# A change to a kernel

A Trainium2 kernel in Tile. Each change is traced through the code before it is run; then its result is given, and at the end why.

## The inputs

From the reference program:

~~~python
D_MODEL = 2048
BATCH = 1
SEQ = 512
DEPTH = 1
DEC_BATCH = 8
DEC_SEQ = 8
PAST_LEN = 4096
PAGE_SIZE = 128
HEAD_DIM = 128
C_A = D_MODEL // 2
C_B = D_MODEL - C_A
H_A = C_A // HEAD_DIM
H_B = C_B // HEAD_DIM
CONV_A = 31
CHUNK = 128
FFN_CONV = 3
D_FF = ((8 * D_MODEL // 3 + 255) // 256) * 256
D_PLE = 256
EPS = 1e-6
kernel_name = "hybrid_conformer_gmlp_decoder_step"
_drawn_inputs = setup_inputs
def setup_inputs(seed: int = 0) -> dict:
    key = jax.random.key(seed)
    ks = jax.random.split(key, 32)
    f32 = jnp.float32
    nrm = lambda k, shp, s: jax.random.normal(k, shp, f32) * s
    return {
        "x_prompt": nrm(ks[0], (BATCH, SEQ, D_MODEL), 1.0),
        "x_sample": nrm(ks[1], (DEC_BATCH, DEC_SEQ, D_MODEL), 1.0),
        "p_prompt": nrm(ks[2], (DEPTH, BATCH, SEQ, D_PLE), 1.0),
        "p_sample": nrm(ks[3], (DEPTH, DEC_BATCH, DEC_SEQ, D_PLE), 1.0),
        "state_conv_a": nrm(ks[4], (DEPTH, DEC_BATCH, CONV_A - 1, C_A), 0.5),
        "state_ffn_conv": nrm(ks[5], (DEPTH, DEC_BATCH, FFN_CONV - 1, 2 * D_FF), 1.0),
        "g_mix": 1.0 + nrm(ks[6], (DEPTH, D_MODEL), 0.1),
        "w_in": nrm(ks[7], (DEPTH, D_MODEL, 2 * C_A + 2 * C_B), D_MODEL ** -0.5),
        "w_dw_a": nrm(ks[8], (DEPTH, CONV_A, C_A), CONV_A ** -0.5),
        "b_dw_a": nrm(ks[9], (DEPTH, C_A), 0.02),
        "g_ln_a": 1.0 + nrm(ks[10], (DEPTH, C_A), 0.1),
        "b_ln_a": nrm(ks[11], (DEPTH, C_A), 0.02),
        "g_ln_v": 1.0 + nrm(ks[12], (DEPTH, C_B), 0.1),
        "b_ln_v": nrm(ks[13], (DEPTH, C_B), 0.02),
        "w_s": nrm(ks[14], (DEPTH, H_B, CHUNK, CHUNK), CHUNK ** -0.5),
        "b_s": nrm(ks[15], (DEPTH, H_B, CHUNK), 0.02),
        "w_out": nrm(ks[16], (DEPTH, C_A + C_B, D_MODEL), (C_A + C_B) ** -0.5),
        "g_ffn": 1.0 + nrm(ks[17], (DEPTH, D_MODEL), 0.1),
        "w_up": nrm(ks[18], (DEPTH, D_MODEL, 2 * D_FF), D_MODEL ** -0.5),
        "w_dw_f": nrm(ks[19], (DEPTH, FFN_CONV, 2 * D_FF), FFN_CONV ** -0.5),
        "b_dw_f": nrm(ks[20], (DEPTH, 2 * D_FF), 0.02),
        "w_down": nrm(ks[21], (DEPTH, D_FF, D_MODEL), D_FF ** -0.5),
        "g_ple": 1.0 + nrm(ks[22], (DEPTH, D_MODEL), 0.1),
        "w_ple_gate": nrm(ks[23], (DEPTH, D_MODEL, D_MODEL), D_MODEL ** -0.5),
        "w_ple_proj": nrm(ks[24], (DEPTH, D_PLE, D_MODEL), D_PLE ** -0.5),
        "g_final": 1.0 + nrm(ks[25], (D_MODEL,), 0.1),
    }
def setup_inputs(seed=0):
    import zlib
    import numpy as np
    out = dict(_drawn_inputs(seed))
    spreads = {}
    factors = {'b_dw_a': 3.487,
     'b_ln_a': 6.928,
     'b_ln_v': 2.774,
     'b_s': 5.907,
     'b_dw_f': 4.402,
     'g_ple': 3.654}
    for name, (base, spread) in spreads.items():
        noise = np.random.default_rng([zlib.crc32(name.encode()), seed]).standard_normal(out[name].shape)
        drawn = base * np.exp(spread * noise) if base else spread * noise
        out[name] = __import__('jax').numpy.asarray(drawn.astype(out[name].dtype))
    for name, factor in factors.items():
        out[name] = (out[name] * factor).astype(out[name].dtype)
    return out
~~~

## The kernel

This version passes the check below.

~~~python
from collections import deque
from contextlib import ExitStack
import concourse.bass as bass
import concourse.tile as tile
from concourse import mybir
from concourse._compat import with_exitstack
F32 = mybir.dt.float32
F32R = mybir.dt.float32r
AF = mybir.ActivationFunctionType
ALU = mybir.AluOpType
PSUM = bass.MemoryType.PSUM
P = 128
D = 2048
KT = D // P
SEQ = 512
DB, DS = 8, 8
HT = 288
TOK = 2 * HT
NA = 8
NB = 8
TAPS = 31
HIST = TAPS - 1
DFF = 5632
NF = DFF // P
DPLE = 256
EPS = 1e-6
EXT = DB * (2 + DS) + 2 + SEQ
RATE1, RATE2 = 1.6, 2.2
LAST = [14, 15]
LATE = [4, 5, 6, 7]
CHUNKS = [6, 6, 6, 6, 5, 5, 5, 5]
VEC = {}
_n = 0
for _name, _w in (("g_mix", KT), ("w_dw_a", NA * TAPS), ("b_dw_a", NA), ("g_ln_a", NA), ("b_ln_a", NA),
                  ("g_ffn", KT), ("w_dw_f", 2 * NF * 3), ("b_dw_f", 2 * NF), ("g_ple", KT), ("g_final", KT)):
    VEC[_name] = _n
    _n += _w
NVEC = _n
UNIT = 8
SUB = 4
def plan():
    groups = []
    def add(phase, w, outs, ks):
        groups.append((phase, [(w, m) for m in outs], list(ks)))
    ks = range(KT)
    def gate(i):
        return NA + i
    def val(i):
        return i
    def vee(j):
        return 3 * NA + j
    def you(j):
        return 2 * NA + j
    add("mix", "w_in", [gate(0), val(0), gate(1)], ks)
    add("mix", "w_in", [val(1)], ks)
    for i in range(2, NA):
        add("mix", "w_in", [vee(i - 2)], ks)
        add("mix", "w_in", [you(i - 2)], ks)
        add("mix", "w_in", [gate(i)], ks)
        add("mix", "w_in", [val(i)], ks)
    add("mix", "w_in", [vee(NB - 2)], ks)
    add("mix", "w_in", [you(NB - 2)], ks)
    add("mix", "w_in", [vee(NB - 1), you(NB - 1)], ks)
    early = [k for k in range(KT) if k not in LATE]
    add("out", "w_out", [0, 1, 2], early)
    for m in range(3, KT):
        add("out", "w_out", [m], early)
    add("out2", "w_out", [0, 1, 2], LATE)
    for m in range(3, KT):
        add("out2", "w_out", [m], LATE)
    j0 = 0
    for c, n in enumerate(CHUNKS):
        js = list(range(j0, j0 + n))
        j0 += n
        ups = [x for j in js for x in (j, NF + j)]
        if c == 0:
            add("up", "w_up", ups[:3], [k for k in early if k < KT - 1] + LATE + [KT - 1])
            ups = ups[3:]
        for m in ups:
            add("up", "w_up", [m], ks)
        add("down", "w_down", [0, 1, 2], js)
        for m in range(3, KT):
            add("down", "w_down", [m], js)
    add("ple", "w_ple_gate", [0, 1, 2], ks)
    for m in range(3):
        add("ple", "w_ple_proj", [m], range(DPLE // P))
    for m in range(3, KT):
        add("ple", "w_ple_proj", [m], range(DPLE // P))
        if m not in LAST:
            add("ple", "w_ple_gate", [m], ks)
    for m in LAST:
        add("tail", "w_ple_gate", [m], ks)
    return groups
def weight_order():
    return [(w, k, m) for _, outs, ks in plan() for k in ks for w, m in outs]
@with_exitstack
def trunk_kernel(ctx: ExitStack, tc: tile.TileContext, A, O):
    nc = tc.nc
    groups = plan()
    order = weight_order()
    n_w = len(order)
    assert n_w % UNIT == 0
    pool = ctx.enter_context(tc.tile_pool(name="sb", bufs=1))
    psum = ctx.enter_context(tc.tile_pool(name="ps", bufs=1, space=PSUM))
    def tl(shape, tag, name, bufs=1, dt=F32):
        return pool.tile(shape, dt, tag=tag, name=name, bufs=bufs)
    def tmp(name, shape=(P, 2, HT)):
        return tl(list(shape), "t", name, bufs=6)
    raws, parts = {}, {}
    def load_unit(u):
        if u in raws or u * UNIT >= n_w:
            return
        t = tl([P, UNIT * P], "raw", f"raw{u}", bufs=3)
        if u == 0:
            nc.sync.dma_start(t[:, : SUB * P], A["wstream"][u][:, : SUB * P])
            nc.sync.dma_start(t[:, SUB * P :], A["wstream"][u][:, SUB * P :])
        else:
            nc.sync.dma_start(t, A["wstream"][u])
        raws[u] = t
    def split_sub(s):
        if s in parts or s * SUB >= n_w:
            return
        u = s * SUB // UNIT
        load_unit(u)
        load_unit(u + 1)
        load_unit(u + 2)
        o = (s * SUB % UNIT) * P
        raw = raws[u][:, o : o + SUB * P]
        spare = s - (n_w // SUB - 4)
        if spare < 0:
            h = tl([P, SUB * P], "wh", f"wh{s}", bufs=4, dt=F32R)
            l = tl([P, SUB * P], "wl", f"wl{s}", bufs=4, dt=F32R)
        else:
            h = tl([P, SUB * P], f"hd{4 + 2 * spare}", f"wh{s}", dt=F32R)
            l = tl([P, SUB * P], f"hd{5 + 2 * spare}", f"wl{s}", dt=F32R)
        nc.scalar.activation(h, raw, AF.Copy)
        nc.vector.tensor_tensor(out=l, in0=raw, in1=h.bitcast(F32), op=ALU.subtract)
        parts[s] = (h, l)
    def weights(i):
        s, o = i // SUB, (i % SUB) * P
        for a in range(s, s + (4 if i >= 12 else 2)):
            split_sub(a)
        h, l = parts[s]
        return h[:, o : o + P], l[:, o : o + P]
    vec = tl([P, NVEC - KT], "vec", "vec")
    vec0 = tl([P, KT], "vec0", "vec0")
    nc.scalar.dma_start(vec0, A["vecs"][:, :KT])
    def v(name, i):
        if name == "g_mix":
            return vec0[:, i : i + 1]
        c = VEC[name] + i - KT
        return vec[:, c : c + 1]
    xh, xl = {}, {}
    def split_in(k, src, scale):
        h = tl([P, 2, HT], f"xh{k}", f"xh{k}", dt=F32R)
        l = tl([P, 2, HT], f"xl{k}", f"xl{k}", dt=F32R)
        if scale is None:
            nc.scalar.activation(h, src, AF.Copy)
            nc.vector.tensor_tensor(out=l, in0=src, in1=h.bitcast(F32), op=ALU.subtract)
        else:
            nc.scalar.activation(h, src, AF.Copy, scale=scale)
            nc.vector.scalar_tensor_tensor(out=l, in0=src, scalar=scale, in1=h.bitcast(F32),
                                           op0=ALU.mult, op1=ALU.subtract)
        xh[k], xl[k] = h, l
    ss = {}
    def add_square(src, first):
        if first:
            ss["t"] = tl([P, 2, HT], "ssq", "ssq")
            nc.scalar.activation(ss["t"], src, AF.Square)
        else:
            q = tmp("sq")
            nc.scalar.activation(q, src, AF.Square)
            nc.vector.tensor_tensor(out=ss["t"], in0=ss["t"], in1=q, op=ALU.add)
    def misc(shape, name):
        return psum.tile(shape, F32, tag="misc", name=name, bufs=2)
    def rms():
        r = tl([P, 2, HT], "r", "r")
        for h in range(2):
            ps = misc([P, HT], "rps")
            nc.tensor.matmul(ps, ones_d, ss["t"][:, h, :], start=True, stop=True)
            nc.scalar.activation(r[:, h, :], ps, AF.Sqrt, bias=eps_t)
            nc.vector.reciprocal(r[:, h, :], r[:, h, :])
        return r
    warm = tl([P, 1], "early", "warm", bufs=2)
    nc.vector.memset(warm, 1.0)
    nc.scalar.activation(warm, warm, AF.Square)
    x0 = []
    for k in range(KT):
        x0.append(tl([P, 2, HT], f"res{k}", f"x0_{k}"))
        nc.sync.dma_start(x0[k], A["xT"][k])
        if k < 3:
            load_unit(k)
    nc.sync.dma_start(vec, A["vecs"][:, KT:])
    ones_d = tl([P, P], "ones_d", "ones_d")
    nc.gpsimd.memset(ones_d, 1.0 / D)
    eps_t = tl([P, 1], "eps", "eps_t")
    nc.gpsimd.memset(eps_t, EPS)
    ones_h = tl([P, P], "ones_h", "ones_h")
    nc.gpsimd.memset(ones_h, 1.0 / P)
    ones_r = tl([P, P], "ones_r", "ones_r", dt=F32R)
    nc.scalar.activation(ones_r, ones_h, AF.Copy)
    cen = tl([P, P], "cen", "cen")
    nc.gpsimd.memset(cen, -1.0 / P)
    nc.gpsimd.affine_select(out=cen, in_=cen, pattern=[[-1, P]], compare_op=ALU.not_equal,
                            fill=1.0 - 1.0 / P, base=0, channel_multiplier=1)
    cen_r = tl([P, P], "cen_r", "cen_r", dt=F32R)
    nc.scalar.activation(cen_r, cen, AF.Copy)
    wsT, rows = [], {}
    def load_mixing():
        for q in range(2):
            t = tl([P, 4, P], f"hd{q}", f"wsT{q}")
            nc.sync.dma_start(t, A["wsT"][:, 4 * q : 4 * q + 4, :])
            nc.gpsimd.affine_select(out=t, in_=t, pattern=[[0, 4], [1, P]], compare_op=ALU.is_ge,
                                    fill=0.0, base=0, channel_multiplier=-1)
            wsT.append(t)
        wsb = tl([DB * DS, NB, DB * DS], "hd2", "wsb")
        nc.gpsimd.memset(wsb, 0.0)
        for b in range(DB):
            nc.sync.dma_start(wsb[b * DS : (b + 1) * DS, :, b * DS : (b + 1) * DS], A["wsT"][0:DS, :, 0:DS])
        nc.gpsimd.affine_select(out=wsb, in_=wsb, pattern=[[0, NB], [1, DB * DS]], compare_op=ALU.is_ge,
                                fill=0.0, base=0, channel_multiplier=-1)
        wsT.append(wsb)
        for n, (name, tag) in enumerate((("b_s", 3), ("g_ln_v", 5), ("b_ln_v", 7))):
            rows[name] = []
            for q in range(2):
                t = tl([P, 4, P], f"hd{tag + q}", f"{name}{q}")
                nc.sync.dma_start(t, A[name][4 * q : 4 * q + 4, :].rearrange("(o h) c -> o h c", o=1)
                                    .to_broadcast([P, 4, P]))
                rows[name].append(t)
    def row(name, h):
        return rows[name][h // 4][:, h % 4, :]
    todo, urgent = deque(), deque()
    state = {"credit": 0.0, "rate": 0.0}
    def deal():
        state["credit"] += state["rate"]
        while (urgent or todo) and state["credit"] > 0:
            cost, f = (urgent or todo).popleft()
            f()
            state["credit"] -= cost
        if not (urgent or todo):
            state["credit"] = min(state["credit"], 0.0)
    def flush():
        while urgent or todo:
            (urgent or todo).popleft()[1]()
    def halves(ap):
        return ap.rearrange("p (a b) -> p a b", a=2)
    def seqs(ap):
        return ap.rearrange("p a (b c) -> p a b c", c=DS)
    res, mix = {}, {}
    held = {}
    r = {}
    def gate_done(i, z):
        g = tmp(f"ag{i}")
        nc.vector.tensor_tensor(out=g, in0=z, in1=r["t"], op=ALU.mult)
        nc.scalar.activation(g, g, AF.Sigmoid)
        nc.vector.tensor_tensor(out=g, in0=g, in1=r["t"], op=ALU.mult)
        held["gate", i] = g
    def val_done(i, acc):
        g = held.pop(("gate", i))
        ep = tl([P, HIST + SEQ], f"hd{9 + i % 3}", f"ep{i}")
        es = tl([P, DB, HIST + DS], "es", f"es{i}", bufs=3)
        nc.gpsimd.memset(ep[:, :HIST], 0.0)
        nc.gpsimd.dma_start(es[:, :, :HIST], A["histA"][i])
        nc.vector.tensor_tensor(out=halves(ep[:, HIST:]), in0=acc[:, :, :256], in1=g[:, :, :256], op=ALU.mult)
        nc.vector.tensor_tensor(out=es[:, :, HIST:].rearrange("p (a b) c -> p a b c", a=2),
                                in0=seqs(acc[:, :, 256:HT]), in1=seqs(g[:, :, 256:HT]), op=ALU.mult)
        nc.gpsimd.dma_start(O["conv_a_prompt"][i], ep[:, SEQ:])
        nc.gpsimd.dma_start(O["conv_a_sample"][i], es[:, :, DS:])
        conv_a(i, ep, es)
    def conv_a(i, ep, es):
        box = {}
        def tap(k):
            w = v("w_dw_a", i * TAPS + k)
            if k == 0:
                box["c"] = tl([P, 2, HT], "cv", f"cv{i}", bufs=2)
                cp, cs = box["c"][:, :, :256], box["c"][:, :, 256:HT]
                b = v("b_dw_a", i)
                tc.keep_in_program_order(nc.vector.tensor_scalar(
                    out=cp, in0=halves(ep[:, :SEQ]), scalar1=w, scalar2=b, op0=ALU.mult, op1=ALU.add))
                tc.keep_in_program_order(nc.vector.tensor_scalar(
                    out=seqs(cs), in0=es[:, :, :DS].rearrange("p (a b) c -> p a b c", a=2),
                    scalar1=w, scalar2=b, op0=ALU.mult, op1=ALU.add))
                return
            cp, cs = box["c"][:, :, :256], box["c"][:, :, 256:HT]
            tc.keep_in_program_order(nc.vector.scalar_tensor_tensor(
                out=cp, in0=halves(ep[:, k : k + SEQ]), scalar=w, in1=cp, op0=ALU.mult, op1=ALU.add))
            tc.keep_in_program_order(nc.vector.scalar_tensor_tensor(
                out=seqs(cs), in0=es[:, :, k : k + DS].rearrange("p (a b) c -> p a b c", a=2),
                scalar=w, in1=seqs(cs), op0=ALU.mult, op1=ALU.add))
        def scratch(n, name, dt=F32):
            return tl([P, 2, HT], f"hd{5 + n}" if i in LATE else f"res{LATE[n]}", f"{name}{i}", dt=dt)
        def parts_of(src):
            h, l = scratch(0, "lnh", F32R), scratch(1, "lnl", F32R)
            nc.scalar.activation(h, src, AF.Copy)
            nc.vector.tensor_tensor(out=l, in0=src, in1=h.bitcast(F32), op=ALU.subtract)
            box["parts"] = (h, l)
        def summed(w, h, name):
            ps = misc([P, HT], name)
            for n in range(2):
                nc.tensor.matmul(ps, w, box["parts"][n][:, h, :], start=n == 0, stop=n == 1)
            return ps
        def centre():
            box["cc"] = scratch(2, "lnc")
            for h in range(2):
                nc.scalar.activation(box["cc"][:, h, :], summed(cen_r, h, "cen"), AF.Copy)
        def square():
            box["q"] = scratch(3, "lnq")
            nc.scalar.activation(box["q"], box["cc"], AF.Square)
            parts_of(box["q"])
        def spread():
            box["s"] = scratch(3, "lns")
            for h in range(2):
                nc.scalar.activation(box["s"][:, h, :], summed(ones_r, h, "var"), AF.Sqrt, bias=eps_t)
        def norm(h):
            x, f = box["cc"][:, h, :], box["s"][:, h, :]
            nc.vector.reciprocal(f, f)
            nc.vector.tensor_tensor(out=x, in0=x, in1=f, op=ALU.mult)
        def fin():
            m = tl([P, 2, HT], f"hd{LATE.index(i)}" if i in LATE else f"res{i}", f"mix{i}")
            nc.scalar.activation(m, box["cc"], AF.Silu, bias=v("b_ln_a", i), scale=v("g_ln_a", i))
            mix[i] = m
        for k in range(TAPS):
            todo.append((0.74, lambda k=k: tap(k)))
        todo.append((1.5, lambda: parts_of(box["c"])))
        todo.append((1.0, centre))
        todo.append((1.5, square))
        todo.append((1.0, spread))
        todo.append((2.2, lambda: norm(0)))
        todo.append((2.2, lambda: norm(1)))
        todo.append((0.1, fin))
    def vee_done(j, acc):
        g = tmp(f"gv{j}")
        nc.vector.tensor_tensor(out=g, in0=acc[:, :, :HT], in1=r["t"], op=ALU.mult)
        gv = tmp(f"gw{j}", (P, TOK))
        nc.scalar.activation(halves(gv[:, :SEQ]), g[:, :, :256], AF.Gelu_apprx_tanh)
        nc.scalar.activation(halves(gv[:, SEQ:]), g[:, :, 256:], AF.Gelu_apprx_tanh)
        box = {}
        def norm():
            ps = misc([P, 4, P], "vps")
            pq = misc([DB * DS, P], "vpq")
            for c in range(4):
                nc.tensor.matmul(ps[:, c, :], gv[:, c * P : (c + 1) * P], cen, start=True, stop=True)
            nc.tensor.matmul(pq, gv[:, SEQ:], cen, start=True, stop=True)
            s = tl([P, 8], "vs", f"vs{j}", bufs=2)
            junk = tl([P, HT], "q", "junk", bufs=2)
            for c in range(4):
                nc.scalar.activation(junk[:, :P], ps[:, c, :], AF.Square, accum_out=s[:, c : c + 1])
            nc.scalar.activation(junk[: DB * DS, :P], pq, AF.Square, accum_out=s[: DB * DS, 4:5])
            for a in (s[:, :4], s[: DB * DS, 4:5]):
                nc.scalar.activation(a, a, AF.Sqrt, bias=eps_t[: a.shape[0]], scale=1.0 / P)
                nc.vector.reciprocal(a, a)
            vn = tl([P, 5, P], "vn", f"vn{j}", bufs=2)
            for c in range(4):
                nc.vector.scalar_tensor_tensor(out=vn[:, c, :], in0=ps[:, c, :], scalar=s[:, c : c + 1],
                                               in1=row("g_ln_v", j), op0=ALU.mult, op1=ALU.mult)
            vs = vn[: DB * DS, 4, :]
            nc.vector.scalar_tensor_tensor(out=vs, in0=pq, scalar=s[: DB * DS, 4:5],
                                           in1=row("g_ln_v", j)[: DB * DS], op0=ALU.mult, op1=ALU.mult)
            nc.vector.tensor_tensor(out=vn[:, :4, :], in0=vn[:, :4, :],
                                    in1=row("b_ln_v", j).unsqueeze(1).to_broadcast([P, 4, P]), op=ALU.add)
            nc.vector.tensor_tensor(out=vs, in0=vs, in1=row("b_ln_v", j)[: DB * DS], op=ALU.add)
            nc.gpsimd.dma_start(O["chunk_v_prompt"][:, j * P : (j + 1) * P], vn[:, 3, :])
            nc.gpsimd.dma_start(O["chunk_v_sample"][:, j * P : (j + 1) * P], vs)
            box["vn"] = vn
        held["vee", j] = (box, norm)
        urgent.append((2.5, norm))
    def you_done(j, acc):
        g = tmp(f"gu{j}")
        nc.vector.tensor_tensor(out=g, in0=acc[:, :, :HT], in1=r["t"], op=ALU.mult)
        nc.scalar.activation(g, g, AF.Gelu_apprx_tanh)
        box, _ = held.pop(("vee", j))
        def mixing():
            vn = box["vn"]
            ps = misc([P, 4, P], "mps")
            pq = misc([P, DB * DS], "mpq")
            for c in range(4):
                nc.tensor.matmul(ps[:, c, :], vn[:, c, :], wsT[j // 4][:, j % 4, :], start=True, stop=True)
            nc.tensor.matmul(pq, vn[: DB * DS, 4, :], wsT[2][:, j, :], start=True, stop=True)
            t = tmp(f"tm{j}")
            b = row("b_s", j)
            nc.vector.tensor_tensor(out=t[:, :, :256].rearrange("p a (b c) -> p a b c", c=P),
                                    in0=ps.rearrange("p (a b) c -> p a b c", a=2),
                                    in1=b.unsqueeze(1).unsqueeze(1).to_broadcast([P, 2, 2, P]), op=ALU.add)
            nc.vector.tensor_tensor(out=seqs(t[:, :, 256:HT]), in0=pq.rearrange("p (a b c) -> p a b c", a=2, c=DS),
                                    in1=b[:, :DS].unsqueeze(1).unsqueeze(1).to_broadcast([P, 2, 4, DS]), op=ALU.add)
            m = tl([P, 2, HT], f"res{NA + j}", f"mix{NA + j}")
            nc.vector.tensor_tensor(out=m, in0=t, in1=g, op=ALU.mult)
            mix[NA + j] = m
        urgent.append((2.1, mixing))
    hid = {}
    up = {}
    chunk = {}
    def up_done(m, acc):
        j = m % NF
        s = chunk["at"][m]
        e = tl([P, EXT], "t", f"ue{m}", bufs=6)
        nc.scalar.activation(e[:, :90].rearrange("p (b c) -> p b c", c=10)[:, :, :2], chunk["hist"][:, s], AF.Copy)
        es = e[:, :80].rearrange("p (a b c) -> p a b c", a=2, c=10)
        nc.vector.tensor_tensor(out=halves(e[:, 82:]), in0=acc[:, :, :256], in1=r["t"][:, :, :256], op=ALU.mult)
        nc.vector.tensor_tensor(out=es[:, :, :, 2:], in0=seqs(acc[:, :, 256:HT]),
                                in1=seqs(r["t"][:, :, 256:HT]), op=ALU.mult)
        nc.scalar.activation(chunk["last"][:, s, :8, :], e[:, :80].rearrange("p (b c) -> p b c", c=10)[:, :, 8:], AF.Copy)
        nc.scalar.activation(chunk["last"][:, s, 8, :], e[:, EXT - 2 :], AF.Copy)
        c = tl([P, EXT - 2], "t", f"uc{m}", bufs=6)
        nc.scalar.activation(c, e[:, 2:], AF.Identity, bias=v("b_dw_f", m), scale=v("w_dw_f", 3 * m + 2))
        for k in (1, 0):
            nc.vector.scalar_tensor_tensor(out=c, in0=e[:, k : k + EXT - 2], scalar=v("w_dw_f", 3 * m + k),
                                           in1=c, op0=ALU.mult, op1=ALU.add)
        if m < NF:
            nc.scalar.activation(c, c, AF.Silu)
            up[j] = c
            return
        g = up.pop(j)
        p = tmp(f"hp{j}")
        nc.vector.tensor_tensor(out=p[:, :, :256], in0=halves(g[:, 80:]), in1=halves(c[:, 80:]), op=ALU.mult)
        cut = lambda a: a[:, :80].rearrange("p (a b c) -> p a b c", a=2, c=10)[:, :, :, :DS]
        nc.vector.tensor_tensor(out=seqs(p[:, :, 256:]), in0=cut(g), in1=cut(c), op=ALU.mult)
        slot = chunk["slot"][j]
        h = tl([P, 2, HT], f"hd{2 * slot}", f"hh{j}", dt=F32R)
        l = tl([P, 2, HT], f"hd{2 * slot + 1}", f"hl{j}", dt=F32R)
        nc.scalar.activation(h, p, AF.Copy)
        nc.vector.tensor_tensor(out=l, in0=p, in1=h.bitcast(F32), op=ALU.subtract)
        hid[j] = (h, l)
    def begin_chunk(c):
        j0 = sum(CHUNKS[:c])
        n = CHUNKS[c]
        ms = [x for j in range(j0, j0 + n) for x in (j, NF + j)]
        chunk["at"] = {m: s for s, m in enumerate(ms)}
        chunk["slot"] = {j: j - j0 for j in range(j0, j0 + n)}
        hist = tl([P, 2 * n, DB + 1, 2], "hist", f"hist{c}", bufs=2)
        last = tl([P, 2 * n, DB + 1, 2], "last", f"last{c}", bufs=2)
        nc.gpsimd.memset(hist[:, :, DB, :], 0.0)
        tc.keep_in_program_order(nc.sync.dma_start(hist[:, :, :DB, :], A["histF"][:, 2 * j0 : 2 * (j0 + n)]))
        chunk["hist"], chunk["last"], chunk["j0"], chunk["n"] = hist, last, j0, n
    def end_chunk():
        j0, n = chunk["j0"], chunk["n"]
        nc.gpsimd.dma_start(O["ffn_conv"][:, 2 * j0 : 2 * (j0 + n)], chunk["last"])
    pending = []
    def splits(scale, done):
        while pending and pending[0] in res and pending[0] not in done:
            k = pending.pop(0)
            split_in(k, res[k], scale and v(scale, k))
    i_w = 0
    prev = None
    n_chunk = -1
    left = {}
    for _, outs, ks in groups:
        for o in outs:
            left[o] = left.get(o, 0) + 1
    ple = {}
    state["rate"] = RATE1
    last_of = {}
    for gi, (phase, outs, ks) in enumerate(groups):
        last_of[phase] = gi
    for gi, (phase, outs, ks) in enumerate(groups):
        w0 = outs[0][0]
        final = gi == last_of[phase]
        if phase == "out" and prev == "mix":
            while urgent or not all(k in mix for k in ks):
                (urgent or todo).popleft()[1]()
            state["rate"] = RATE2
            for k in ks:
                if k not in split_now:
                    split_in(k, mix[k], None)
        if phase == "out2" and prev == "out":
            while todo:
                todo.popleft()[1]()
            state["rate"] = 0.0
            for k in ks:
                split_in(k, mix[k], None)
            r.clear()
        if phase == "up" and prev == "out2":
            for k in LATE:
                split_in(k, res[k], v("g_ffn", k))
            r["t"] = rms()
        if phase == "up" and prev != "up":
            n_chunk += 1
            begin_chunk(n_chunk)
        if phase == "down" and prev == "up":
            end_chunk()
        if phase == "ple" and prev == "down":
            r["t"] = rms()
            for k in range(DPLE // P):
                pt = tmp(f"p{k}")
                nc.sync.dma_start(pt, A["pT"][k])
                h = tl([P, 2, HT], f"hd{2 * k}", f"ph{k}", dt=F32R)
                l = tl([P, 2, HT], f"hd{2 * k + 1}", f"pl{k}", dt=F32R)
                nc.scalar.activation(h, pt, AF.Copy)
                nc.vector.tensor_tensor(out=l, in0=pt, in1=h.bitcast(F32), op=ALU.subtract)
                ple[k] = (h, l)
        prev = phase
        if phase == "tail":
            break
        accs = [psum.tile([P, 2, 512], F32, tag="acc", name=f"acc{gi}_{n}", bufs=3) for n in range(len(outs))]
        xr = {}
        if phase == "out":
            for _, m in outs:
                xr[m] = tmp(f"xr{m}")
                nc.sync.dma_start(xr[m], A["xT"][m])
        split_now = set()
        if gi == 0:
            split_sub(0)
            split_in(0, x0[0], v("g_mix", 0))
            split_in(1, x0[1], v("g_mix", 1))
        for ki, k in enumerate(ks):
            if gi == 0 and k == 10:
                load_mixing()
            if w0 == "w_down":
                bh, bl = hid[k]
            elif w0 == "w_ple_proj":
                bh, bl = ple[k]
            else:
                bh, bl = xh[k], xl[k]
            for n, (w, m) in enumerate(outs):
                assert order[i_w] == (w, k, m)
                wh, wl = weights(i_w)
                i_w += 1
                st, sp = ki == 0, ki == len(ks) - 1
                for h in range(2):
                    nc.tensor.matmul(accs[n][:, h, :HT], wh, bh[:, h, :], start=st, stop=False)
                for h in range(2):
                    nc.tensor.matmul(accs[n][:, h, :HT], wh, bl[:, h, :], start=False, stop=False)
                for h in range(2):
                    nc.tensor.matmul(accs[n][:, h, :HT], wl, bh[:, h, :], start=False, stop=sp)
                if i_w % SUB == 0:
                    deal()
            if gi == 0:
                if k + 2 < KT:
                    split_in(k + 2, x0[k + 2], v("g_mix", k + 2))
                if k >= 2:
                    add_square(x0[k - 2], k == 2)
            if final and phase == "mix" and k in mix and k not in LATE:
                split_in(k, mix[k], None)
                split_now.add(k)
        first_gate = None
        if gi == 0:
            add_square(x0[KT - 2], False)
            add_square(x0[KT - 1], False)
            first_gate = tmp("ag_raw")
            nc.scalar.activation(first_gate, accs[0][:, :, :HT], AF.Copy)
            r["t"] = rms()
        for n, (w, m) in enumerate(outs):
            acc = accs[n]
            if w == "w_in":
                if m < NA:
                    val_done(m, acc)
                elif m < 2 * NA:
                    gate_done(m - NA, acc[:, :, :HT] if first_gate is None or n else first_gate)
                elif m < 3 * NA:
                    you_done(m - 2 * NA, acc)
                else:
                    vee_done(m - 3 * NA, acc)
            elif w == "w_out":
                if phase == "out":
                    res[m] = tl([P, 2, HT], f"res{m}", f"x1_{m}")
                    nc.vector.tensor_tensor(out=res[m], in0=acc[:, :, :HT], in1=xr[m], op=ALU.add)
                else:
                    nc.vector.tensor_tensor(out=res[m], in0=acc[:, :, :HT], in1=res[m], op=ALU.add)
                    if m not in LATE:
                        split_in(m, res[m], v("g_ffn", m))
                    add_square(res[m], m == 0)
            elif w == "w_up":
                up_done(m, acc)
            elif w == "w_down":
                nc.vector.tensor_tensor(out=res[m], in0=acc[:, :, :HT], in1=res[m], op=ALU.add)
                if n_chunk == len(CHUNKS) - 1:
                    split_in(m, res[m], v("g_ple", m))
                    add_square(res[m], m == 0)
            elif w == "w_ple_gate" and m not in held:
                g = tmp(f"pg{m}")
                nc.vector.tensor_tensor(out=g, in0=acc[:, :, :HT], in1=r["t"], op=ALU.mult)
                nc.scalar.activation(g, g, AF.Sigmoid)
                if ("proj", m) in held:
                    a = held.pop(("proj", m))
                    finish_ple = True
                    nc.vector.tensor_tensor(out=g, in0=a[:, :, :HT], in1=g, op=ALU.mult)
                else:
                    held["pgate", m] = g
                    finish_ple = False
            else:
                if ("pgate", m) in held:
                    g = held.pop(("pgate", m))
                    nc.vector.tensor_tensor(out=g, in0=acc[:, :, :HT], in1=g, op=ALU.mult)
                    finish_ple = True
                else:
                    held["proj", m] = acc
                    finish_ple = False
                    if m in LAST:
                        a = tmp(f"pp{m}")
                        nc.scalar.activation(a, acc[:, :, :HT], AF.Copy)
                        held["proj", m] = a
            if phase == "ple" and finish_ple:
                nc.vector.tensor_tensor(out=res[m], in0=res[m], in1=g, op=ALU.add)
                add_square(res[m], m == 0)
    accs = {m: psum.tile([P, 2, 512], F32, tag="acc", name=f"acc_{m}", bufs=3) for m in LAST}
    gates = {m: tmp(f"pg{m}") for m in LAST}
    squares = {m: tmp(f"sq{m}") for m in LAST}
    def gate_half(m, h, then=None):
        acc = accs[m]
        for k in range(KT):
            i = i_w + LAST.index(m) * KT + k
            assert order[i] == ("w_ple_gate", k, m)
            wh, wl = weights(i)
            nc.tensor.matmul(acc[:, h, :HT], wh, xh[k][:, h, :], start=k == 0, stop=False)
            nc.tensor.matmul(acc[:, h, :HT], wh, xl[k][:, h, :], start=False, stop=False)
            nc.tensor.matmul(acc[:, h, :HT], wl, xh[k][:, h, :], start=False, stop=k == KT - 1)
            if k == 9 and then is not None:
                then()
        with tc.high_priority(offset=400):
            gate_rest(m, h, acc)
    def gate_rest(m, h, acc):
        g = gates[m][:, h, :]
        nc.vector.tensor_tensor(out=g, in0=acc[:, h, :HT], in1=r["t"][:, h, :], op=ALU.mult)
        sig[m, h] = nc.scalar.activation(g, g, AF.Sigmoid).ins
        p = held["proj", m][:, h, :]
        nc.vector.tensor_tensor(out=p, in0=g, in1=p, op=ALU.mult)
        x = res[m][:, h, :]
        nc.vector.tensor_tensor(out=x, in0=x, in1=p, op=ALU.add)
        nc.scalar.activation(squares[m][:, h, :], x, AF.Square)
        if m == LAST[-1]:
            early = tl([P, 1], "early", f"early{h}", bufs=2)
            nc.scalar.activation(early, squares[m][:, h, :1], AF.Sqrt)
    def finish_half(h):
        ps = misc([P, HT], "rps")
        nc.tensor.matmul(ps, ones_d, ss["t"][:, h, :], start=True, stop=False)
        for m in LAST:
            nc.tensor.matmul(ps, ones_d, squares[m][:, h, :], start=False, stop=m == LAST[-1])
        f = tl([P, HT], "q", f"rf{h}", bufs=2)
        with tc.high_priority(offset=400):
            root = nc.scalar.activation(f, ps, AF.Sqrt, bias=eps_t).ins
            nc.vector.reciprocal(f, f)
        with tc.issue_after(root):
            scale_half(1, rest if h == 0 else LAST)
        for q in range(KT // 2):
            if h == 0:
                y = tl([P, 2, HT], "cv" if q % 2 else "vn", f"y{h}_{q}", bufs=2)
                for k in range(2):
                    x = res[2 * q + k][:, h, :]
                    nc.vector.tensor_tensor(out=y[:, k, :], in0=x, in1=f, op=ALU.mult)
            else:
                y = scaled[q]
                nc.vector.tensor_tensor(out=y, in0=y, in1=f.unsqueeze(1).to_broadcast([P, 2, HT]), op=ALU.mult)
            nc.sync.dma_start(O["yT"][2 * q : 2 * q + 2, :, h, :].rearrange("k p t -> p k t"), y)
    scaled, sig = {}, {}
    def scale_half(h, ks):
        for k in ks:
            x = res[k][:, h, :]
            if h == 0:
                o = x
            else:
                if k % 2 == 0:
                    tag, bufs = (f"hd{k // 2}", 1) if k < 8 else ("raw", 3) if k < 14 else ("cv", 2)
                    scaled[k // 2] = tl([P, 2, HT], tag, f"y1_{k // 2}", bufs=bufs)
                o = scaled[k // 2][:, k % 2, :]
            nc.scalar.activation(o, x, AF.Copy, scale=v("g_final", k))
    rest = range(KT - len(LAST))
    gate_half(LAST[0], 0)
    with tc.issue_after(sig[LAST[0], 0]):
        scale_half(0, rest)
    gate_half(LAST[1], 0)
    scale_half(0, LAST)
    gate_half(LAST[0], 1, lambda: finish_half(0))
    gate_half(LAST[1], 1)
    finish_half(1)
_OUTS = [("yT", (KT, P, 2, HT)), ("conv_a_prompt", (NA, P, HIST)), ("conv_a_sample", (NA, P, DB, HIST)),
         ("ffn_conv", (P, 2 * NF, DB + 1, 2)), ("chunk_v_prompt", (P, NB * P)), ("chunk_v_sample", (DB * DS, NB * P))]
def _tokens(prompt, sample):
    import numpy as np
    c = prompt.shape[-1]
    a = np.concatenate([prompt.reshape(2, 256, c), sample.reshape(2, 32, c)], axis=1)
    return np.ascontiguousarray(a.transpose(2, 0, 1)).reshape(c // P, P, 2, HT)
def kernel(**inputs):
    import numpy as np
    import concourse.bacc as _bacc
    import concourse.tile as _tile
    from concourse.bass_utils import run_bass_kernel_spmd as _run
    I = {k: np.asarray(a) for k, a in inputs.items()}
    W = {k: I[k][0] for k in ("w_in", "w_out", "w_up", "w_down", "w_ple_gate", "w_ple_proj")}
    stream = np.stack([W[w][k * P : (k + 1) * P, m * P : (m + 1) * P] for w, k, m in weight_order()])
    n = stream.shape[0]
    stream = np.ascontiguousarray(stream.reshape(n // UNIT, UNIT, P, P).transpose(0, 2, 1, 3))
    def chan(a):
        a = a.reshape(a.shape[:-1] + (-1, P))
        a = np.moveaxis(a, (-1, -2), (0, 1))
        return a.reshape(P, -1)
    vecs = np.concatenate([chan(I[k][0]) if k != "g_final" else chan(I[k]) for k in VEC], axis=1)
    arrays = {
        "wstream": stream.reshape(n // UNIT, P, UNIT * P),
        "vecs": np.ascontiguousarray(vecs),
        "xT": _tokens(I["x_prompt"][0], I["x_sample"]),
        "pT": _tokens(I["p_prompt"][0, 0], I["p_sample"][0]),
        "wsT": np.ascontiguousarray(I["w_s"][0].transpose(2, 0, 1)),
        "b_s": np.ascontiguousarray(I["b_s"][0]),
        "g_ln_v": np.ascontiguousarray(I["g_ln_v"][0].reshape(NB, P)),
        "b_ln_v": np.ascontiguousarray(I["b_ln_v"][0].reshape(NB, P)),
        "histA": np.ascontiguousarray(I["state_conv_a"][0].transpose(2, 0, 1)).reshape(NA, P, DB, HIST),
    }
    hf = I["state_ffn_conv"][0].transpose(2, 0, 1).reshape(2, NF, P, DB, 2)
    arrays["histF"] = np.ascontiguousarray(hf.transpose(2, 1, 0, 3, 4)).reshape(P, 2 * NF, DB, 2)
    nc = _bacc.Bacc("TRN2", target_bir_lowering=False, num_devices=1)
    A = {k: nc.dram_tensor(f"in_{k}", a.shape, F32, kind="ExternalInput").ap() for k, a in arrays.items()}
    O = {k: nc.dram_tensor(f"out_{k}", s, F32, kind="ExternalOutput").ap() for k, s in _OUTS}
    with _tile.TileContext(nc) as tc:
        trunk_kernel(tc, A, O)
    g = _run(nc, [{f"in_{k}": a for k, a in arrays.items()}], core_ids=[0]).results[0]
    g = {k: np.asarray(g[f"out_{k}"]) for k, _ in _OUTS}
    y = g["yT"].reshape(D, 2, HT).transpose(1, 2, 0)
    y_prompt = np.ascontiguousarray(y[:, :256]).reshape(1, SEQ, D)
    y_sample = np.ascontiguousarray(y[:, 256:]).reshape(DB, DS, D)
    cap = np.ascontiguousarray(g["conv_a_prompt"].reshape(NA * P, HIST).T)[None, None]
    cas = np.ascontiguousarray(g["conv_a_sample"].reshape(NA * P, DB, HIST).transpose(1, 2, 0))[None]
    f = g["ffn_conv"].reshape(P, NF, 2, DB + 1, 2).transpose(3, 4, 2, 1, 0).reshape(DB + 1, 2, 2 * DFF)
    ffp = np.ascontiguousarray(f[DB:])[None]
    ffs = np.ascontiguousarray(f[:DB])[None]
    cvp = np.ascontiguousarray(g["chunk_v_prompt"])[None, None]
    cvs = np.ascontiguousarray(g["chunk_v_sample"]).reshape(1, DB, DS, NB * P)
    return y_prompt, y_sample, cap, cas, ffp, ffs, cvp, cvs
~~~

## The check

Each version is built for the chip and then run in the instruction-level simulator with its race detector on. The run must end, and the outputs must be finite and agree with the reference within bounds. A version can fail by a data race, a semaphore race, a deadlock, NaN or inf, wrong values, a read of memory that it has not written, or a refusal by the build. The simulator fills memory that was never written with NaN and refuses most reads of bytes that still belong to an earlier tile. Tile gives a tile its slot at its first write; tiles of one tag take their slots in the order in which the code first writes them, while other ready work may be reordered; a deadlock over slots is found when the kernel is built.

## Change 1, to the kernel above

~~~diff
--- before.py
+++ after.py
@@ -25,9 +25,9 @@
 DPLE = 256
 EPS = 1e-6
 EXT = DB * (2 + DS) + 2 + SEQ
-RATE1, RATE2 = 1.6, 2.2
+RATE1, RATE2 = 1.65, 1.6
 LAST = [14, 15]
-LATE = [4, 5, 6, 7]
+LATE = [5, 6, 7]
 CHUNKS = [6, 6, 6, 6, 5, 5, 5, 5]
 VEC = {}
 _n = 0
@@ -256,6 +256,8 @@
         nc.vector.tensor_tensor(out=g, in0=g, in1=r["t"], op=ALU.mult)
         held["gate", i] = g
     def val_done(i, acc):
+        while i >= 3 and i - 3 not in mix:
+            todo.popleft()[1]()
         g = held.pop(("gate", i))
         ep = tl([P, HIST + SEQ], f"hd{9 + i % 3}", f"ep{i}")
         es = tl([P, DB, HIST + DS], "es", f"es{i}", bufs=3)
@@ -288,7 +290,7 @@
                 out=seqs(cs), in0=es[:, :, k : k + DS].rearrange("p (a b) c -> p a b c", a=2),
                 scalar=w, in1=seqs(cs), op0=ALU.mult, op1=ALU.add))
         def scratch(n, name, dt=F32):
-            return tl([P, 2, HT], f"hd{5 + n}" if i in LATE else f"res{LATE[n]}", f"{name}{i}", dt=dt)
+            return tl([P, 2, HT], f"hd{5 + n}" if i > LATE[0] else f"res{LATE[n]}", f"{name}{i}", dt=dt)
         def parts_of(src):
             h, l = scratch(0, "lnh", F32R), scratch(1, "lnl", F32R)
             nc.scalar.activation(h, src, AF.Copy)
@@ -304,11 +306,10 @@
             for h in range(2):
                 nc.scalar.activation(box["cc"][:, h, :], summed(cen_r, h, "cen"), AF.Copy)
         def square():
-            box["q"] = scratch(3, "lnq")
-            nc.scalar.activation(box["q"], box["cc"], AF.Square)
-            parts_of(box["q"])
+            nc.scalar.activation(box["c"], box["cc"], AF.Square)
+            parts_of(box["c"])
         def spread():
-            box["s"] = scratch(3, "lns")
+            box["s"] = box["c"]
             for h in range(2):
                 nc.scalar.activation(box["s"][:, h, :], summed(ones_r, h, "var"), AF.Sqrt, bias=eps_t)
         def norm(h):
~~~

### Trace

1. The diff, hunk by hunk.
 - `RATE1, RATE2 = 1.65, 1.6` alters how many queued items `deal()` emits per four weights in the mix and out phases.
 - `LATE = [5, 6, 7]` changes the `ks` lists in `plan()`, the tags of `mix4..mix7` and of the conv scratch, and which k are split at `out2` and `up`.
 - `val_done` gains a loop that pops `todo` until `i - 3 in mix`, ahead of the first write of `ep{i}` (tags hd9..hd11).
 - `scratch` takes hd5.. only if `i > LATE[0]`, otherwise `res{LATE[n]}`, which is res5, res6, res7.
 - `square` and `spread` use `box["c"]` (tag cv, bufs 2) in place of scratch 3.

2. Stream and k lists. `early` is now 0-4 and 8-15, 13 entries. Out has 16·13 = 208 weights and out2 has 16·3 = 48, together 256 as before, so `n_w` and the tail are unchanged. The first up group runs 0-4, 8-14, 5, 6, 7, 15, which is 16 entries. Host and kernel both use `plan()`, so `order[i_w] == (w, k, m)` holds. Out groups are now 39 and then 13 weights, so a sub-tile of four can straddle two groups. With `weights(i)` splitting s..s+3, the tile `wh{s+3}` takes the slot of `wh{s-1}`, whose matmuls are all emitted already, so four slots suffice.

3. Scratch indices. After the change n is 0 (lnh), 1 (lnl) or 2 (lnc). The call with n = 3 is gone, so `LATE[n]` with three entries stays in range. Closed.

4. In-place square and spread. Do they destroy something still needed? The taps fill c over `:256` and `256:HT`, so the whole tile is written. `parts_of(c)` makes h and l, and `centre` reads only those into cc. After that c is dead, and `nc.scalar.activation(box["c"], box["cc"], AF.Square)` overwrites it. `parts_of(box["c"])` rewrites lnh and lnl in the same tags; the earlier ones were last read by the cen matmuls, emitted before. `spread` reads those parts through PSUM and writes the Sqrt into c; `norm` reads `f` = c. ScalarE writes fp32 into SBUF, which is legal. The reads and writes on ScalarE, VectorE and TensorE are all tile accesses, so the dependences are tracked. The Trainium skill's VectorE page warns that a same-engine read after write needs a semaphore; here both go through tracked tiles.

5. cv lifetime. cv{i} now lives to `norm(1)`. The todo queue is first in, first out, so tap 0 of conv i+1 follows `fin` of conv i, and two slots are enough.

6. Emission by hand. One conv costs 31·0.74 + 1.5 + 1 + 1.5 + 1 + 2.2 + 2.2 + 0.1 = 32.44. From i = 2 on, each i has 64 weights, 16 deals, 26.4 credit, less 4.6 for norm and mixing: 21.8.
 - After `val(1)`: 6.6 emitted. At `val_done(2)`: 28.4; at 3: 50.2 (conv 0 ends at 32.44, no forced pop).
 - At 4: 72.0 against 64.88, none forced. At 5: 93.8 against 97.32, so conv 2 is forced to its end.
 - At 6: 119.1, forced to 129.76. At 7: 151.6, forced to 162.2, so conv 4 is complete.
 - The rest of mix has 64 weights, 26.4 less 4.6, so about 21.8 of conv 5 is emitted: about 29 taps, no scratch yet.

7. The forced loop. Can `todo.popleft()` meet an empty queue? Conv i-3 was appended three `val_done` calls earlier and its `fin` sets `mix[i-3]`, so the loop stops there. The popped items use cv, es, ep, misc, res and hd tags, none of tag t, so the held gate tile and the pending urgent tiles do not change order. All taps of ep{i-3} are now emitted before ep{i} takes its slot, which orders hd9..hd11 and the three es slots.

8. Scratch in res5..res7 for conv 0..4. Does x0_5..x0_7 still hold those slots? x0 is read by `split_in` and `add_square` in group 0, all emitted before the first `parts_of`. The slots free up.

9. Conv 5 is in LATE yet uses res5..res7. Could `x1_5` be written first, so that lnh5 waits for a tile that lives to the end? At out start the loop drains urgent and finds mix 0-4 and 8-15 all present. About 10.6 of conv 5 is left; at 1.6 per deal that is about 7 deals, 28 weights. The first out group alone has 39 weights, and `res[5]` is written after 39 + 3·13 = 78. Conv 5 is therefore emitted through `fin` before `x1_0`, and x1_5, x1_6 and x1_7 follow it in code order. A rounding of one item leaves some 12 deals spare. No cycle.

10. Conv 6 and 7 use hd5..hd7, which held `g_ln_v` and `b_ln_v` rows. Their last readers are the norms, with norm 7 urgent and drained at out start. Conv 6 begins only after conv 5 ends in the first out group, so its lnh6 comes after every row reader. cc6 in hd7 lives to `fin` 6, and lnc7 comes later in the queue. Out has 52 deals, 83.2 credit, against 10.6 + 64.9; any remainder is drained at out2.

11. mix tags. mix5, mix6, mix7 go to hd0, hd1, hd2, replacing wsT0, wsT1 and wsb, whose last readers are mixings up to 7, also drained by out start. mix4 goes to res4, free since x0_4; `split_in(4, mix[4])` reads it in the last mix group or at out start, before x1_4 in the third out group.

12. xh/xl4. Its mix version is read until the last mix group; the split for 4 follows the k = 4 matmuls there. In out2, m = 4 is not in LATE, so `split_in(4, res[4], ...)` rewrites xh4 after the out matmuls; out2 reads only 5, 6, 7. The up phase splits 5, 6, 7 once out2 has ended. Each tile is written under its tag before the first up matmul.

13. PSUM and space. misc and acc keep their counts and shapes, and `centre` and `spread` still open one misc tile at a time. No tag is added and no tile enlarged.

14. Weighing. The riskiest new access is conv 5's scratch in res5..res7, the slots of x1_5..x1_7; the emission count in step 9 closes it. Next is hd5..hd7 for conv 6, closed by the urgent drain at out start. No fault was found, so the forecast is a pass, with the residual risk in the slot order.

Verdict before the run: it passes the check (chance of passing: 90 in 100).

### Result

The version passed the check.

## Why change 1 passed

A near version deadlocked:

~~~text
DeadlockException: Deadlock detected!
Tile hist2_12049 (needed by I-12051, InstMemset from kernel.py::432) is waiting for a slot of tag 'hist' of pool 'sb' (bufs=2); all of that tag's slots are held by hist0_7439, hist1_9744.
Tile lnl4_4666 (needed by I-4668, InstTensorTensor from kernel.py::295) is waiting for a slot of tag 'hd6' of pool 'sb' (bufs=1); all of that tag's slots are held by g_ln_v1_453.
Tile wh140_5383 (needed by I-5385, InstActivation from kernel.py::136) is waiting for a slot of tag 'wh' of pool 'sb' (bufs=4); all of that tag's slots are held by wh136_5236, wh137_5268, wh138_5304, wh139_5338.
[cut]
~~~

From that version to this one:

~~~diff
--- before.py
+++ after.py
@@ -26,7 +26,7 @@
 EPS = 1e-6
 EXT = DB * (2 + DS) + 2 + SEQ
-RATE1, RATE2 = 1.7, 2.0
+RATE1, RATE2 = 1.65, 1.6
 LAST = [14, 15]
-LATE = [4, 5, 6, 7]
+LATE = [5, 6, 7]
 CHUNKS = [6, 6, 6, 6, 5, 5, 5, 5]
 VEC = {}
@@ -257,4 +257,6 @@
         held["gate", i] = g
     def val_done(i, acc):
+        while i >= 3 and i - 3 not in mix:
+            todo.popleft()[1]()
         g = held.pop(("gate", i))
         ep = tl([P, HIST + SEQ], f"hd{9 + i % 3}", f"ep{i}")
@@ -289,5 +291,5 @@
                 scalar=w, in1=seqs(cs), op0=ALU.mult, op1=ALU.add))
         def scratch(n, name, dt=F32):
-            return tl([P, 2, HT], f"hd{5 + n}" if i in LATE else f"res{LATE[n]}", f"{name}{i}", dt=dt)
+            return tl([P, 2, HT], f"hd{5 + n}" if i > LATE[0] else f"res{LATE[n]}", f"{name}{i}", dt=dt)
         def parts_of(src):
             h, l = scratch(0, "lnh", F32R), scratch(1, "lnl", F32R)
@@ -305,9 +307,8 @@
                 nc.scalar.activation(box["cc"][:, h, :], summed(cen_r, h, "cen"), AF.Copy)
         def square():
-            box["q"] = scratch(3, "lnq")
-            nc.scalar.activation(box["q"], box["cc"], AF.Square)
-            parts_of(box["q"])
+            nc.scalar.activation(box["c"], box["cc"], AF.Square)
+            parts_of(box["c"])
         def spread():
-            box["s"] = scratch(3, "lns")
+            box["s"] = box["c"]
             for h in range(2):
                 nc.scalar.activation(box["s"][:, h, :], summed(ones_r, h, "var"), AF.Sqrt, bias=eps_t)
~~~

The place that could most easily have broken is conv 4's layer-norm scratch. The passing version completes conv 4 during mix, since `val_done(7)` pops `todo` until `mix[4]` exists, and `norm` 7 still has to read `g_ln_v1` in `hd6`. `if i > LATE[0]` with `LATE = [5, 6, 7]` sends convs 0 to 5 to res5, res6 and res7, which x0 has left. Convs 6 and 7 reach hd5 to hd7 only after the urgent drain at out start has emitted `norm` 7.

The near version has `if i in LATE` with 4 in the list, so its `lnl4` needs `hd6`. The message names that wait, held by `g_ln_v1`. At `RATE1` 1.7, mix has 116 deals after its first group (which has nothing queued), 197.2 credit, less 32.2 for urgent work: 165.0. Conv 4's parts start at 152.7 and its centre at 154.2, both ahead of `norm` 7.

The likely cycle, as the message is cut: the `cen` tiles of tag misc wait for `lnl4`, and `norm` 7's misc tile comes after them. At 1.6 the first kernel reaches 153.4, before `centre`, which by this count protected it.

Rule: tiles of one tag get slots in code order (stated for Tile; the wait is in the message).

On a chip. No chip run of this version is shown, and a pass in the simulator leaves that open.

The trace in hindsight. The forecast was right. Step 10 decided it: conv 6 is the first to use hd5 to hd7, after every row reader; step 8 puts conv 4 in res5 to res7. Recounted: 32.44 per conv, 21.8 per trip, 162.2 forced at `val_done(7)`, 78 weights before `res[5]`, 52 deals and 83.2 against 75.5. Step 14 ranks res5 to res7 above hd5 to hd7, while the near version failed at the latter. The pass settles the slot-order doubts of steps 9 and 10. No step rested on left-out lines.

To carry over. When a change moves scratch to tags that held other tiles, or alters the rate at which queued work is emitted, count when the first new write is emitted and check that every reader of the old tile is emitted before it, or at least does not depend on that write or on work behind it.
